# Start of the kernel: loads of the first chunk and x, first RMS-norm statistics from a token-major copy of x, and the step table of the first set

A Trainium2 kernel in Tile, reviewed for correctness before it was run.

## The reference

~~~python
import math
import jax, jax.numpy as jnp
from jax import lax
import numpy as np
D_MODEL = 2048
BATCH = 1
SEQ = 256
DEPTH = 2
N_MIXERS = 2
ATT_GROUPS = ((128, 1), (512, 4), (2048, 16))
N_GROUPS = len(ATT_GROUPS)
HEAD_DIM = 128
HEADS_PER_GROUP = D_MODEL // HEAD_DIM
ATT_WIDTH = HEADS_PER_GROUP * HEAD_DIM
A_IN_COLS = 3 * N_GROUPS * ATT_WIDTH + ATT_WIDTH
BLOCK = 128
N_BUCKETS = 32
MAX_DISTANCE = 2048
CONV_WIDTH = 31
CONV_CH = D_MODEL
B_IN_COLS = 3 * CONV_CH
EPS = 1e-6
N_A = (DEPTH + 1) // 2
N_B = DEPTH // 2
kernel_name = "hybrid_dilated_attn_conformer_conv"
def _rmsnorm(x, g):
    xf = x.astype(jnp.float32)
    y = xf * lax.rsqrt(jnp.mean(xf * xf, axis=-1, keepdims=True) + EPS) * g.astype(jnp.float32)
    return y.astype(x.dtype)
def _head_rms(t, g):
    tf = t.astype(jnp.float32)
    return tf * lax.rsqrt(jnp.mean(tf * tf, axis=-1, keepdims=True) + EPS) * g.astype(jnp.float32)
def _t5_bucket(dist):
    max_exact = N_BUCKETS // 2
    is_small = dist < max_exact
    ratio = jnp.log(jnp.maximum(dist, 1).astype(jnp.float32) / max_exact) / math.log(MAX_DISTANCE / max_exact)
    large = max_exact + (ratio * (N_BUCKETS - max_exact)).astype(jnp.int32)
    large = jnp.minimum(large, N_BUCKETS - 1)
    return jnp.where(is_small, dist, large)
def _dilated_window_attention(q, k, v, bias_table, window, dilation):
    B, S, H, Dh = q.shape
    steps = window // dilation
    L = S // dilation
    Lp = -(-L // BLOCK) * BLOCK
    nb = Lp // BLOCK
    def gather(t):
        t = t.reshape(B, L, dilation, H, Dh).transpose(0, 2, 1, 3, 4).reshape(B * dilation, L, H, Dh)
        t = jnp.pad(t, ((0, 0), (0, Lp - L), (0, 0), (0, 0)))
        return t.reshape(B * dilation, nb, BLOCK, H, Dh)
    def with_prev(t):
        prev = jnp.pad(t[:, :-1], ((0, 0), (1, 0), (0, 0), (0, 0), (0, 0)))
        return jnp.concatenate([prev, t], axis=2)
    qb = gather(q)
    kk = with_prev(gather(k))
    vv = with_prev(gather(v))
    s = jnp.einsum('bnqhd,bnkhd->bnhqk', qb, kk) * (Dh ** -0.5)
    qi = jnp.arange(BLOCK)[:, None] + BLOCK
    kj = jnp.arange(2 * BLOCK)[None, :]
    step = qi - kj
    in_window = (step >= 0) & (step <= steps)
    bucket = _t5_bucket(jnp.maximum(step, 0) * dilation)
    bias = bias_table.astype(jnp.float32)[bucket].transpose(2, 0, 1)
    blk_ok = (jnp.arange(nb)[:, None, None] > 0) | (kj[None] >= BLOCK)
    mask = in_window[None] & blk_ok
    s = jnp.where(mask[None, :, None], s + bias[None, None], -jnp.inf)
    m = jnp.max(s, axis=-1, keepdims=True)
    p = jnp.exp(s - m)
    l = jnp.sum(p, axis=-1, keepdims=True)
    o = jnp.einsum('bnhqk,bnkhd->bnqhd', p / l, vv)
    lse = (m + jnp.log(l))[..., 0].transpose(0, 1, 3, 2)
    o = o.reshape(B * dilation, Lp, H, Dh)[:, :L]
    o = o.reshape(B, dilation, L, H, Dh).transpose(0, 2, 1, 3, 4).reshape(B, S, H, Dh)
    lse = lse.reshape(B * dilation, Lp, H)[:, :L]
    lse = lse.reshape(B, dilation, L, H).transpose(0, 2, 1, 3).reshape(B, S, H)
    return o, lse
def _mixer_a(h, w_in, q_gain, k_gain, w_out, rel_bias):
    B, S, _ = h.shape
    proj = h @ w_in
    qkv = proj[..., :3 * N_GROUPS * ATT_WIDTH].reshape(B, S, N_GROUPS, 3, HEADS_PER_GROUP, HEAD_DIM)
    z = proj[..., 3 * N_GROUPS * ATT_WIDTH:]
    outs, lses = [], []
    for g, (window, dilation) in enumerate(ATT_GROUPS):
        q = _head_rms(qkv[:, :, g, 0], q_gain[g])
        k = _head_rms(qkv[:, :, g, 1], k_gain[g])
        v = qkv[:, :, g, 2].astype(jnp.float32)
        table = rel_bias[:, g * HEADS_PER_GROUP:(g + 1) * HEADS_PER_GROUP]
        o, lse = _dilated_window_attention(q, k, v, table, window, dilation)
        outs.append(o)
        lses.append(lse)
    w = jax.nn.softmax(jnp.stack(lses, axis=0), axis=0)
    o = jnp.sum(w[..., None] * jnp.stack(outs, axis=0), axis=0)
    y = o.reshape(B, S, ATT_WIDTH) * jax.nn.silu(z.astype(jnp.float32))
    return y.astype(h.dtype) @ w_out
def _mixer_b(h, w_in, b_in, conv_w, conv_b, ln_g, ln_b, w_out, b_out):
    proj = h @ w_in + b_in
    a, ga, z = jnp.split(proj, 3, axis=-1)
    u = a * jax.nn.sigmoid(ga)
    u = lax.conv_general_dilated(
        u, conv_w[:, None, :].astype(u.dtype), window_strides=(1,),
        padding=((CONV_WIDTH - 1, 0),), dimension_numbers=('NWC', 'WIO', 'NWC'),
        feature_group_count=CONV_CH) + conv_b
    uf = u.astype(jnp.float32)
    mu = jnp.mean(uf, axis=-1, keepdims=True)
    var = jnp.mean(jnp.square(uf - mu), axis=-1, keepdims=True)
    uf = (uf - mu) * lax.rsqrt(var + EPS) * ln_g.astype(jnp.float32) + ln_b.astype(jnp.float32)
    y = jax.nn.silu(uf) * jax.nn.silu(z.astype(jnp.float32))
    return y.astype(h.dtype) @ w_out + b_out
def setup_inputs(seed: int = 0) -> dict:
    key = jax.random.key(seed)
    ks = jax.random.split(key, 16)
    f32 = jnp.float32
    nrm = lambda k, shape, scale: jax.random.normal(k, shape, f32) * scale
    return {
        "x": nrm(ks[0], (BATCH, SEQ, D_MODEL), 1.0),
        "norm_g": 1.0 + nrm(ks[1], (DEPTH, D_MODEL), 0.02),
        "rel_bias": nrm(ks[2], (N_BUCKETS, N_GROUPS * HEADS_PER_GROUP), 0.3),
        "a_w_in": nrm(ks[3], (N_A, D_MODEL, A_IN_COLS), D_MODEL ** -0.5),
        "a_q_gain": 1.0 + nrm(ks[4], (N_A, N_GROUPS, HEAD_DIM), 0.02),
        "a_k_gain": 1.0 + nrm(ks[5], (N_A, N_GROUPS, HEAD_DIM), 0.02),
        "a_w_out": nrm(ks[6], (N_A, ATT_WIDTH, D_MODEL), ATT_WIDTH ** -0.5),
        "b_w_in": nrm(ks[7], (N_B, D_MODEL, B_IN_COLS), D_MODEL ** -0.5),
        "b_b_in": nrm(ks[8], (N_B, B_IN_COLS), 0.02),
        "b_conv_w": nrm(ks[9], (N_B, CONV_WIDTH, CONV_CH), CONV_WIDTH ** -0.5),
        "b_conv_b": nrm(ks[10], (N_B, CONV_CH), 0.02),
        "b_ln_g": 1.0 + nrm(ks[11], (N_B, CONV_CH), 0.02),
        "b_ln_b": nrm(ks[12], (N_B, CONV_CH), 0.02),
        "b_w_out": nrm(ks[13], (N_B, CONV_CH, D_MODEL), CONV_CH ** -0.5),
        "b_b_out": nrm(ks[14], (N_B, D_MODEL), 0.02),
    }
def reference(x, norm_g, rel_bias, a_w_in, a_q_gain, a_k_gain, a_w_out,
              b_w_in, b_b_in, b_conv_w, b_conv_b, b_ln_g, b_ln_b, b_w_out, b_b_out):
    for i in range(DEPTH):
        h = _rmsnorm(x, norm_g[i])
        j = i // N_MIXERS
        if i % N_MIXERS == 0:
            x = x + _mixer_a(h, a_w_in[j], a_q_gain[j], a_k_gain[j], a_w_out[j], rel_bias)
        else:
            x = x + _mixer_b(h, b_w_in[j], b_b_in[j], b_conv_w[j], b_conv_b[j],
                             b_ln_g[j], b_ln_b[j], b_w_out[j], b_b_out[j])
    return x
_drawn_inputs = setup_inputs
def setup_inputs(seed=0):
    import zlib
    import numpy as np
    out = dict(_drawn_inputs(seed))
    spreads = {}
    factors = {'norm_g': 4.993,
     'a_q_gain': 8.0,
     'a_k_gain': 8.0,
     'b_b_in': 5.621,
     'b_conv_b': 11.226,
     'b_ln_g': 28.649,
     'b_ln_b': 28.76,
     'b_b_out': 23.864}
    for name, (base, spread) in spreads.items():
        noise = np.random.default_rng([zlib.crc32(name.encode()), seed]).standard_normal(out[name].shape)
        drawn = base * np.exp(spread * noise) if base else spread * noise
        out[name] = __import__('jax').numpy.asarray(drawn.astype(out[name].dtype))
    for name, factor in factors.items():
        out[name] = (out[name] * factor).astype(out[name].dtype)
    return out
~~~

## The kernel before

This version passed the check below.

~~~python
import math
from contextlib import ExitStack
import numpy as np
import concourse.bass as bass
import concourse.tile as tile
from concourse import mybir
from concourse.masks import make_identity
from concourse._compat import with_exitstack
F32 = mybir.dt.float32
F32R = mybir.dt.float32r
AF = mybir.ActivationFunctionType
ALU = mybir.AluOpType
AX = mybir.AxisListType
P = 128
D = 2048
S = 256
KT = D // P
NH = 16
NG = 3
DILATION = (1, 4, 16)
WINDOW = (128, 512, 2048)
NSET = 8
CG = 5
TAPS = 31
EPS = 1e-6
NEG = -1.0e30
N_BUCKETS = 32
MAX_DISTANCE = 2048
V_G0, V_G1, V_QG, V_KG, V_BIN = 0, 16, 32, 35, 38
V_CB, V_LG, V_LB, V_BO, V_CW = 86, 102, 118, 134, 150
V_N = V_CW + KT * TAPS
V_HEAD = V_BIN
@with_exitstack
def hybrid_kernel(ctx: ExitStack, tc: tile.TileContext, x_perm, x_nat, vecs, rel, onehot, maskrow,
                  w_in, w_out, v_in, v_out, out):
    nc = tc.nc
    cpool = ctx.enter_context(tc.tile_pool(name="cpool", bufs=1))
    wpool = ctx.enter_context(tc.tile_pool(name="wpool", bufs=5))
    bpool = ctx.enter_context(tc.tile_pool(name="bpool", bufs=1))
    dram = ctx.enter_context(tc.tile_pool(name="dram", bufs=1, space=bass.MemoryType.DRAM))
    psum = ctx.enter_context(tc.tile_pool(name="psum", bufs=1, space=bass.MemoryType.PSUM))
    ctx.enter_context(tc.manual_schedule())
    def bank(tag, name, bufs):
        return psum.tile([P, 512], F32, tag=tag, name=name, bufs=bufs)
    def acc_tile(name):
        return bank("acc", name, 4)
    def t_tile(name):
        return bank("t", name, 2)
    N_A = NSET * CG * 8
    N_WO = N_A + 2 * KT
    N_VI = N_WO + 6 * KT
    N_ALL = N_VI + 2 * KT
    LEAD = 3
    steps = {}
    def at(n, fn, *args):
        steps.setdefault(n, []).append((fn, args))
    units, z_next = [], 0
    for j in range(KT):
        units += [2 * j, 2 * j + 1]
        if j % 2 and j > 2:
            units.append(32 + z_next)
            z_next += 1
    units += [32 + j for j in range(z_next, KT)]
    def source(n):
        if n < N_A:
            return w_in[n]
        if n < N_WO:
            return w_out[n - N_A]
        if n < N_VI:
            return v_in[2 * units[(n - N_WO) // 2] + (n - N_WO) % 2]
        return v_out[n - N_VI]
    def low_engine(n):
        if n < N_WO + 8:
            return nc.gpsimd if N_A + 3 <= n < N_A + 16 else nc.vector
        if n < N_VI - 3:
            return nc.gpsimd
        return nc.vector if n % 3 == 1 else nc.gpsimd
    staged = {}
    def stage(n, parts=1):
        raw = wpool.tile([P, 1024], F32, tag="raw", name=f"raw{n}")
        hi = wpool.tile([P, 1024], F32R, tag="hi", name=f"hi{n}")
        lo = wpool.tile([P, 1024], F32R, tag="lo", name=f"lo{n}")
        for p in range(parts):
            sl = slice(p * 1024 // parts, (p + 1) * 1024 // parts)
            nc.sync.dma_start(raw[:, sl], source(n)[:, sl])
            nc.scalar.copy(hi[:, sl], raw[:, sl])
            low_engine(n).tensor_tensor(lo[:, sl], raw[:, sl], hi[:, sl].bitcast(F32), op=ALU.subtract)
        staged[n] = hi, lo
    vec = cpool.tile([P, V_N], F32, name="vec")
    ident = cpool.tile([P, P], F32, name="ident")
    ones = cpool.tile([P, 1], F32, name="ones")
    nhalf = cpool.tile([P, 4], F32, name="nhalf")
    nc.gpsimd.memset(ones, 1.0)
    nc.gpsimd.memset(nhalf, -0.5)
    def rsqrt_mean(dst, src, count, n):
        nc.gpsimd.tensor_scalar(dst, src, 1.0 / count, EPS, op0=ALU.mult, op1=ALU.add)
        nc.gpsimd.tensor_tensor(dst, dst, nhalf[:, :n], op=ALU.pow)
    xh = bpool.tile([P, KT, S], F32R, tag="xh", name="xh")
    xl = bpool.tile([P, KT, S], F32R, tag="xl", name="xl")
    yh = bpool.tile([P, NH, S], F32R, tag="yh", name="yh")
    yl = bpool.tile([P, NH, S], F32R, tag="yl", name="yl")
    ph1 = ExitStack()
    apool = ph1.enter_context(tc.tile_pool(name="apool", bufs=1))
    r0 = cpool.tile([P, 2], F32, name="r0")
    nr0 = cpool.tile([P, 2], F32, name="nr0")
    gqk = cpool.tile([P, NG], F32, name="gqk")
    ssx = apool.tile([P, S], F32, name="ssx")
    def load_x(c):
        xr = apool.tile([P, 2, S], F32, tag=("sc", "pr")[c % 2], name=f"xr{c}", bufs=2)
        if c == 0:
            stage(0, 2)
            nc.sync.dma_start(xr[:, 0:1], x_perm[:, 0:1, :])
            nc.sync.dma_start(vec[:, :V_HEAD], vecs[:, :V_HEAD])
        else:
            nc.sync.dma_start(xr, x_perm[:, c * 2:(c + 1) * 2, :])
        for i in range(2):
            k = c * 2 + i
            if k == 1:
                nc.sync.dma_start(xr[:, 1:2], x_perm[:, 1:2, :])
            g0 = vec[:, V_G0 + k:V_G0 + k + 1]
            nc.scalar.activation(xh[:, k, :], xr[:, i, :], AF.Copy, scale=g0)
            nc.vector.scalar_tensor_tensor(xl[:, k, :], xr[:, i, :], g0, xh[:, k, :].bitcast(F32),
                                           op0=ALU.mult, op1=ALU.subtract)
        sq = apool.tile([P, 2, S], F32, tag="sq", name=f"xsq{c}", bufs=2)
        nc.gpsimd.tensor_tensor(sq, xr, xr, op=ALU.mult)
        if c == 0:
            nc.gpsimd.tensor_tensor(ssx, sq[:, 0], sq[:, 1], op=ALU.add)
        else:
            nc.gpsimd.tensor_tensor(sq[:, 0], sq[:, 0], sq[:, 1], op=ALU.add)
            nc.gpsimd.tensor_tensor(ssx, ssx, sq[:, 0], op=ALU.add)
    def warm_up():
        ps = t_tile("ps_warm")
        for i in range(16):
            nc.tensor.transpose(ps[:, (i % 4) * P:(i % 4 + 1) * P], ident, ident)
        e = cpool.tile([P, 4], F32, name="e_warm")
        nc.scalar.activation(e, nhalf, AF.Exp)
    def token_sums(ps, c0, src):
        for b in range(2):
            nc.tensor.matmul(ps[:, c0 + b:c0 + b + 1], lhsT=src[:, b * P:(b + 1) * P], rhs=ones, start=True, stop=True)
    def first_norm():
        ps = t_tile("ps_r0")
        token_sums(ps, 0, ssx)
        st = cpool.tile([P, 2], F32, name="st_r0")
        nc.vector.tensor_copy(st, ps[:, :2])
        rsqrt_mean(r0, st, D, 2)
        nc.gpsimd.tensor_scalar(nr0, r0, -1.0, 0.0, op0=ALU.mult, op1=ALU.add)
        nc.vector.scalar_tensor_tensor(gqk, vec[:, V_QG:V_QG + NG], P ** -0.5, vec[:, V_KG:V_KG + NG],
                                       op0=ALU.mult, op1=ALU.mult)
        nc.sync.dma_start(vec[:, V_HEAD:], vecs[:, V_HEAD:])
    btab = dram.tile([NH, 4096], F32, name="btab")
    brow = {}
    def bias_load(f):
        if f == 0:
            brow["rb"] = apool.tile([N_BUCKETS, NG * NH], F32, name="rb")
            nc.sync.dma_start(brow["rb"], rel)
            brow["oh"] = apool.tile([N_BUCKETS, 1024], F32, tag="bt", name="oh", bufs=2)
            brow["row"] = apool.tile([NH, 1024], F32, tag="bt", name="row", bufs=2)
            brow["oh_r"] = apool.tile([N_BUCKETS, 1024], F32R, tag="pp", name="oh_r", bufs=1)
        nc.sync.dma_start(brow["oh"], onehot[:, f * 1024:(f + 1) * 1024])
        nc.sync.dma_start(brow["row"], bass.AP(tensor=maskrow.tensor, offset=maskrow.offset + f * 1024,
                                               ap=[[0, NH], [1, 1024]]))
    def bias_split(f):
        if f == 0:
            brow["hi"] = apool.tile([N_BUCKETS, NG * NH], F32R, name="rb_hi")
            brow["lo"] = apool.tile([N_BUCKETS, NG * NH], F32R, name="rb_lo")
            nc.scalar.copy(brow["hi"], brow["rb"])
            nc.vector.tensor_tensor(brow["lo"], brow["rb"], brow["hi"].bitcast(F32), op=ALU.subtract)
        nc.scalar.copy(brow["oh_r"], brow["oh"])
    def bias_rows(f, half):
        ps = t_tile(f"ps_b{f}_{half}")
        for g, c0, c1 in (((0, 0, 512),), ((1, 0, 256), (2, 256, 512)))[half]:
            for i, part in enumerate(("hi", "lo")):
                nc.tensor.matmul(ps[:NH, c0:c1], lhsT=brow[part][:, g * NH:(g + 1) * NH],
                                 rhs=brow["oh_r"][:, half * 512 + c0:half * 512 + c1], start=i == 0, stop=i == 1)
        row = brow["row"][:, half * 512:(half + 1) * 512]
        nc.vector.tensor_tensor(row, ps[:NH, :], row, op=ALU.add)
    def bias_store(f):
        nc.sync.dma_start(btab[:, f * 1024:(f + 1) * 1024], brow["row"])
    for f in range(4):
        at(8 + 6 * f, bias_load, f)
        at(10 + 6 * f, bias_split, f)
        at(11 + 6 * f, bias_rows, f, 0)
        at(12 + 6 * f, bias_rows, f, 1)
        at(13 + 6 * f, bias_store, f)
    biases = {}
    def load_bias(head):
        bt = apool.tile([P, 2, 512], F32, tag="bt", name=f"bt{head}", bufs=2)
        base = btab[:, :]
        for f in range(4):
            src = bass.AP(tensor=base.tensor, offset=base.offset + head * 4096 + f * 1024,
                          ap=[[1, 64], [128, 8], [1, 64]])
            p0 = (f % 2) * 64
            nc.sync.dma_start(bt[p0:p0 + 64, f // 2, :].rearrange("p (s i) -> p s i", s=8), src)
        biases[head] = bt
    acc_a = {}
    def project(n):
        hi, lo = staged.pop(n)
        cg, kc = divmod(n, 8)
        if kc == 0:
            acc_a[cg] = [acc_tile(f"acc{cg}_{b}") for b in range(2)]
        acc = acc_a[cg]
        for i in range(2):
            k = kc * 2 + i
            wh, wl = hi[:, i * 512:(i + 1) * 512], lo[:, i * 512:(i + 1) * 512]
            for b in range(2):
                sl = slice(b * P, (b + 1) * P)
                nc.tensor.matmul(acc[b], lhsT=xh[:, k, sl], rhs=wh, start=k == 0, stop=False)
                nc.tensor.matmul(acc[b], lhsT=xl[:, k, sl], rhs=wh, start=False, stop=False)
                nc.tensor.matmul(acc[b], lhsT=xh[:, k, sl], rhs=wl, start=False, stop=k == KT - 1)
    class Set:
        pass
    sets = [Set() for _ in range(NSET)]
    for hs in range(NSET):
        sets[hs].qk, sets[hs].qn, sets[hs].rq, sets[hs].pq, sets[hs].pp = {}, {}, {}, {}, {}
        sets[hs].hs = hs
    def qk_sums(hs, g):
        acc = acc_a[hs * CG + g]
        for b in range(2):
            n = f"{hs}_{g}_{b}"
            sq = apool.tile([P, 4, P], F32, tag="sq", name=f"sq{n}", bufs=2)
            nc.scalar.activation(sq, acc[b].rearrange("p (c d) -> p c d", c=4), AF.Square, scale=r0[:, b:b + 1])
            ss = apool.tile([P, 4], F32, tag="ss", name=f"ss{n}", bufs=2)
            nc.vector.tensor_reduce(ss, sq, op=ALU.add, axis=AX.X)
            rq = apool.tile([P, 4], F32, tag="rq", name=f"rq{n}", bufs=2)
            rsqrt_mean(rq, ss, P, 4)
            nc.gpsimd.tensor_scalar(rq, rq, r0[:, b:b + 1], 0.0, op0=ALU.mult, op1=ALU.add)
            sets[hs].rq[g, b] = rq
    def qk_norm(hs, g):
        acc = acc_a.pop(hs * CG + g)
        for b in range(2):
            qn = apool.tile([P, 4, P], F32, tag="qn", name=f"qn{hs}_{g}_{b}", bufs=2)
            nc.vector.tensor_tensor(qn, acc[b].rearrange("p (c d) -> p c d", c=4),
                                    sets[hs].rq[g, b][:, :, None].to_broadcast([P, 4, P]), op=ALU.mult)
            sets[hs].qn[g, b] = qn
    def qk_turn(hs, g, b):
        ps = t_tile(f"psq{hs}_{g}_{b}").rearrange("p (c d) -> p c d", c=4)
        qn = sets[hs].qn.pop((g, b))
        for c in range(4):
            nc.tensor.transpose(ps[:, c, :], qn[:, c, :], ident)
        sets[hs].pq[g, b] = ps
    def qk_split(hs, g, b):
        if b == 0:
            sets[hs].qk[g] = apool.tile([P, 4, 2, S], F32R, tag="qk", name=f"qk{hs}_{g}", bufs=3)
        qk = sets[hs].qk[g]
        ps = sets[hs].pq.pop((g, b))
        sl = slice(b * P, (b + 1) * P)
        qh, ql, kh, kl = qk[:, 0:2, 0, sl], qk[:, 0:2, 1, sl], qk[:, 2:4, 0, sl], qk[:, 2:4, 1, sl]
        nc.scalar.copy(qh, ps[:, 0:2])
        nc.scalar.activation(kh, ps[:, 2:4], AF.Copy, scale=gqk[:, g:g + 1])
        nc.vector.tensor_tensor(ql, ps[:, 0:2], qh.bitcast(F32), op=ALU.subtract)
        nc.vector.scalar_tensor_tensor(kl, ps[:, 2:4], gqk[:, g:g + 1], kh.bitcast(F32), op0=ALU.mult, op1=ALU.subtract)
    def v_split(hs, part, width):
        acc = acc_a[hs * CG + 3 + part]
        out_ = []
        for b in range(2):
            vh = apool.tile([P, width], F32R, tag=f"vh{part}", name=f"vh{hs}_{part}_{b}", bufs=2)
            vl = apool.tile([P, width], F32R, tag=f"vl{part}", name=f"vl{hs}_{part}_{b}", bufs=2)
            nc.scalar.activation(vh, acc[b][:, :width], AF.Copy, scale=r0[:, b:b + 1])
            nc.vector.scalar_tensor_tensor(vl, acc[b][:, :width], r0[:, b:b + 1], vh.bitcast(F32),
                                           op0=ALU.mult, op1=ALU.subtract)
            out_.append((vh, vl))
        if part == 0:
            sets[hs].v01 = out_
        else:
            sets[hs].v2 = out_
    def z_take(hs):
        acc = acc_a.pop(hs * CG + 4)
        sets[hs].zs = []
        for b in range(2):
            zs = apool.tile([P, S], F32, tag="zs", name=f"zs{hs}_{b}", bufs=2)
            nc.scalar.activation(zs, acc[b][:, 256:512], AF.Copy, scale=r0[:, b:b + 1])
            sets[hs].zs.append(zs)
    def z_gate(hs, b):
        zs = sets[hs].zs[b]
        e = apool.tile([P, S], F32, tag="e", name=f"e{hs}_{b}", bufs=2)
        nc.scalar.activation(e, zs, AF.Exp, scale=-1.0)
        nc.vector.tensor_scalar(e, e, 1.0, None, op0=ALU.add)
        nc.vector.reciprocal(e, e)
        nc.vector.tensor_tensor(zs, zs, e, op=ALU.mult)
    class Unit:
        pass
    def scores(u):
        sl = slice(u.b * P, (u.b + 1) * P)
        u.ps = bank("s", f"s{u.n}", 1)
        u.py = t_tile(f"sy{u.n}").rearrange("p (g c k) -> p g c k", g=2, c=2)
        q, k = u.set.qk[0][:, u.h], u.set.qk[0][:, 2 + u.h]
        for n, (i, j) in enumerate(((0, 0), (0, 1), (1, 0))):
            nc.tensor.matmul(u.ps[:, :S], lhsT=q[:, i, sl], rhs=k[:, j, :], start=n == 0, stop=n == 2)
        for g in range(2):
            q, k = u.set.qk[1 + g][:, u.h], u.set.qk[1 + g][:, 2 + u.h]
            nc.tensor.matmul(u.py[:, g], lhsT=q[:, 0, sl], rhs=k[:, :, sl], start=True, stop=False, skip_group_check=True)
            nc.tensor.matmul(u.py[:, g, 0, :], lhsT=q[:, 1, sl], rhs=k[:, 0, sl], start=False, stop=True,
                             skip_group_check=True)
    def softmax(u):
        sc = apool.tile([P, 512], F32, tag="sc", name=f"sc{u.n}", bufs=2)
        u.m = apool.tile([P, 4], F32, tag="m", name=f"m{u.n}", bufs=4)
        bias = biases[u.head][:, u.b, :].rearrange("p (s i) -> p s i", s=8)[:, :, ::-1]
        s8 = sc.rearrange("p (s i) -> p s i", s=8)
        s4 = sc[:, S:].rearrange("p (g k) -> p g k", g=2)
        nc.vector.tensor_tensor(s8[:, 0:4], u.ps[:, :S].rearrange("p (s i) -> p s i", s=4), bias[:, 0:4], op=ALU.add)
        nc.vector.tensor_tensor(s8[:, 4:8].rearrange("p (g s) i -> p g s i", g=2),
                                u.py[:, :, 0, :].rearrange("p g (s i) -> p g s i", s=2),
                                bias[:, 4:8].rearrange("p (g s) i -> p g s i", g=2), op=ALU.add)
        nc.vector.tensor_tensor(s4, s4, u.py[:, :, 1, :], op=ALU.add)
        nc.vector.tensor_reduce(u.m[:, 1:2], sc, op=ALU.max, axis=AX.X, negate=True)
        u.pr = apool.tile([P, 4, P], F32, tag="pr", name=f"pr{u.n}", bufs=2)
        nc.scalar.activation(u.pr.rearrange("p a b -> p (a b)"), sc, AF.Exp, bias=u.m[:, 1:2], accum_out=u.m[:, 2:3])
    def weigh(u):
        nc.vector.reciprocal(u.m[:, 3:4], u.m[:, 2:3])
        pr = u.pr.rearrange("p a b -> p (a b)")
        nc.gpsimd.tensor_scalar(pr, pr, u.m[:, 3:4], 0.0, op0=ALU.mult, op1=ALU.add)
    def turn(u):
        u.pt = t_tile(f"pt{u.n}").rearrange("p (c q) -> p c q", c=4)
        for c in range(4):
            nc.tensor.transpose(u.pt[:, c, :], u.pr[:, c, :], ident)
    def split(u):
        if u.b == 0:
            u.set.pp[u.h] = apool.tile([P, 4, 4, P], F32R, tag="pp", name=f"pp{u.n}", bufs=1)
        pp = u.set.pp[u.h]
        hi, lo = pp[:, :, 1 + u.b, :], pp[:, :, 3 * u.b, :]
        nc.scalar.copy(hi, u.pt)
        nc.vector.tensor_tensor(lo, u.pt, hi.bitcast(F32), op=ALU.subtract)
    def values(st, h):
        pp, v01, v2 = st.pp.pop(h), st.v01, st.v2
        st.po = bank("o", f"o{st.hs}_{h}", 1)
        po = st.po
        cs = slice(h * P, (h + 1) * P)
        for i in range(2):
            vh, vl = v01[i]
            for n, (w, m) in enumerate(((vh, pp[:, i, 1:3, :]), (vh, pp[:, i, 0:4:3, :]), (vl, pp[:, i, 1:3, :]))):
                nc.tensor.matmul(po[:, P:3 * P], lhsT=w[:, cs], rhs=m, start=i == 0 and n == 0, stop=False,
                                 skip_group_check=True)
        for b in range(2):
            q0 = (1 + b) * P
            for i, ((vh, vl), col) in enumerate(((v01[b], 2 + h), (v2[b], h))):
                cs = slice(col * P, (col + 1) * P)
                nc.tensor.matmul(po[:, 2 * b * P:2 * (b + 1) * P], lhsT=vh[:, cs], rhs=pp[:, 2 + i, 2 * b:2 * b + 2, :],
                                 start=False, stop=False, skip_group_check=True)
                nc.tensor.matmul(po[:, q0:q0 + P], lhsT=vl[:, cs], rhs=pp[:, 2 + i, 1 + b, :],
                                 start=False, stop=i == 1, skip_group_check=True)
    def gated(st, h):
        po = st.po.rearrange("p (c q) -> p c q", c=4)
        xs = apool.tile([P, 2, P], F32, tag="xs", name=f"xs{st.hs}_{h}", bufs=1)
        st.y = apool.tile([P, 2, P], F32, tag="y", name=f"y{st.hs}_{h}", bufs=2)
        nc.scalar.copy(xs, po[:, 0:4:3, :])
        nc.vector.tensor_tensor(st.y, po[:, 1:3, :], xs, op=ALU.add)
        nc.vector.tensor_tensor(st.y, st.y, st.gz[:, h, :, :], op=ALU.mult)
    def y_split(st, h):
        head = 2 * st.hs + h
        src = st.y.rearrange("p b (f i) -> p (b f) i", f=2)
        hi = yh[:, head, :].rearrange("p (i f) -> p f i", f=4)
        lo = yl[:, head, :].rearrange("p (i f) -> p f i", f=4)
        nc.scalar.copy(hi, src)
        nc.vector.tensor_tensor(lo, src, hi.bitcast(F32), op=ALU.subtract)
    def z_turn(hs):
        ps = bank("o", f"pz{hs}", 1) if hs == NSET - 1 else t_tile(f"pz{hs}")
        sets[hs].pz = ps.rearrange("p (h b q) -> p h b q", h=2, b=2)
        for h in range(2):
            for b in range(2):
                nc.tensor.transpose(sets[hs].pz[:, h, b, :], sets[hs].zs[b][:, h * P:(h + 1) * P], ident)
    def z_put(hs):
        sets[hs].gz = apool.tile([P, 2, 2, P], F32, tag="gz", name=f"gz{hs}", bufs=1)
        nc.scalar.copy(sets[hs].gz, sets[hs].pz)
    for hs in range(NSET):
        n0 = hs * CG * 8
        last = hs == NSET - 1
        for h in range(2):
            at(n0 + 34 + 2 * h, load_bias, 2 * hs + h)
        for g in range(NG):
            e = n0 + g * 8 + 7
            if e == 7:
                at(e + 1, first_norm)
                at(e + 2, qk_sums, hs, g)
            else:
                at(e + 1, qk_sums, hs, g)
            at(e + 3, qk_norm, hs, g)
            late = 2 * (hs > 0 and g == 0)
            at(e + late + 4, qk_turn, hs, g, 0)
            at(e + late + 5, qk_split, hs, g, 0)
            at(e + 3 * late // 2 + 5, qk_turn, hs, g, 1)
            at(e + 3 * late // 2 + 6, qk_split, hs, g, 1)
        at(n0 + 32, v_split, hs, 0, 512)
        e = n0 + 39
        at(e + 1 - last, v_split, hs, 1, 256)
        at(e + 1 - last, z_take, hs)
        at(e + 2 + last, z_gate, hs, 0)
        at(e + 3 + 2 * last, z_gate, hs, 1)
        for i in range(4):
            u = Unit()
            u.set, u.h, u.b, u.head, u.n = sets[hs], i // 2, i % 2, 2 * hs + i // 2, f"{hs}_{i}"
            t = e + 1 + 2 * i if last else e + 3 + 3 * i
            for dt, fn in ((0, scores), (1, softmax), (2, weigh), (3, turn), (4, split)):
                at(t + dt, fn, u)
            if u.b == 1:
                at(t + 5, values, sets[hs], u.h)
                at(t + 6, gated, sets[hs], u.h)
                at(t + 7, y_split, sets[hs], u.h)
        at(e + 4 + 2 * last, z_turn, hs)
        at(e + 5 + 2 * last, z_put, hs)
    oacc = {}
    def project_out(n, n0, mh, ml, tag):
        hi, lo = staged.pop(n)
        m = n - n0
        if m < KT:
            if m == 0:
                oacc["w"] = [acc_tile(f"{tag}w{i}") for i in range(4)]
            for ct in range(8):
                acc = oacc["w"][ct // 2][:, (ct % 2) * S:(ct % 2 + 1) * S]
                wh, wl = hi[:, ct * P:(ct + 1) * P], lo[:, ct * P:(ct + 1) * P]
                nc.tensor.matmul(acc, lhsT=wh, rhs=mh[:, m, :], start=m == 0 and ct % 2 == 0, stop=False,
                                 skip_group_check=True)
                nc.tensor.matmul(acc, lhsT=wh, rhs=ml[:, m, :], start=False, stop=False, skip_group_check=True)
                nc.tensor.matmul(acc, lhsT=wl, rhs=mh[:, m, :], start=False, stop=m == KT - 1, skip_group_check=True)
                oacc[ct] = acc
        else:
            ct, half = 8 + (m - KT) // 2, m % 2
            if half == 0:
                oacc[ct] = acc_tile(f"{tag}{ct}")[:, :S]
            products(oacc[ct], hi, lo, half, mh, ml)
    def products(acc, hi, lo, half, mh, ml):
        for i in range(8):
            k = half * 8 + i
            wh, wl = hi[:, i * P:(i + 1) * P], lo[:, i * P:(i + 1) * P]
            nc.tensor.matmul(acc, lhsT=wh, rhs=mh[:, k, :], start=k == 0, stop=False)
            nc.tensor.matmul(acc, lhsT=wh, rhs=ml[:, k, :], start=False, stop=False)
            nc.tensor.matmul(acc, lhsT=wl, rhs=mh[:, k, :], start=False, stop=k == KT - 1)
    f = Set()
    def load_residual():
        f.x1 = bpool.tile([P, KT, S], F32, tag="xh", name="x1")
        for q in range(4):
            at(N_A + 1 + 2 * q, nc.sync.dma_start, f.x1[:, q * 4:(q + 1) * 4, :], x_nat[:, q * 4:(q + 1) * 4, :])
    def open_second():
        ph1.close()
        f.pool = ctx.enter_context(tc.tile_pool(name="fpool", bufs=1))
        f.hh = f.pool.tile([P, KT, S], F32R, name="hh")
        f.hl = f.pool.tile([P, KT, S], F32R, name="hl")
        f.gate = f.pool.tile([P, KT, S], F32, name="gate")
        f.d = bpool.tile([P, KT, S], F32, tag="xl", name="d")
        f.ss1 = f.pool.tile([P, S], F32, name="ss1")
        f.r1 = f.pool.tile([P, S], F32, name="r1")
        f.mu = f.pool.tile([P, S], F32, name="mu")
        f.usum = f.pool.tile([P, S], F32, name="usum")
        f.dsum = f.pool.tile([P, S], F32, name="dsum")
        f.qsum = f.pool.tile([P, S], F32, name="qsum")
    def residual(ct):
        nc.vector.tensor_tensor(f.x1[:, ct, :], oacc.pop(ct), f.x1[:, ct, :], op=ALU.add)
    def square_sum(ct):
        if ct == 0:
            nc.scalar.activation(f.ss1, f.x1[:, ct, :], AF.Square)
            return
        sq = f.pool.tile([P, S], F32, tag="sq1", name=f"sq1_{ct}", bufs=2)
        nc.scalar.activation(sq, f.x1[:, ct, :], AF.Square)
        (nc.vector if ct == KT - 1 else nc.gpsimd).tensor_tensor(f.ss1, f.ss1, sq, op=ALU.add)
    def h_split(ct):
        g1 = vec[:, V_G1 + ct:V_G1 + ct + 1]
        nc.scalar.activation(f.hh[:, ct, :], f.x1[:, ct, :], AF.Copy, scale=g1)
        nc.vector.scalar_tensor_tensor(f.hl[:, ct, :], f.x1[:, ct, :], g1, f.hh[:, ct, :].bitcast(F32),
                                       op0=ALU.mult, op1=ALU.subtract)
    at(N_A, load_residual)
    at(N_A + 14, open_second)
    for ct in range(KT):
        if ct < 8:
            at(N_A + KT - 1, residual, ct)
            at(N_A + KT + ct // 2, h_split, ct)
            at(N_A + KT + ct // 2, square_sum, ct)
        else:
            e = N_A + KT + 2 * (ct - 8) + 1
            at(e, residual, ct)
            at(e, h_split, ct)
            at(e, square_sum, ct)
    def spread(ps, c0, col):
        for b in range(2):
            nc.tensor.matmul(ps[:, c0 + b * P:c0 + (b + 1) * P], lhsT=col[:, b:b + 1].to_broadcast([P, P]), rhs=ident,
                             start=True, stop=True)
    def r1_sums():
        f.ps = acc_tile("ps_r1")
        token_sums(f.ps, 0, f.ss1)
        st = f.pool.tile([P, 2], F32, name="st_r1")
        nc.vector.tensor_copy(st, f.ps[:, :2])
        f.rc = f.pool.tile([P, 2], F32, name="rc_r1")
        rsqrt_mean(f.rc, st, D, 2)
    def r1_spread():
        spread(f.ps, S, f.rc)
        nc.scalar.copy(f.r1, f.ps[:, S:2 * S])
    at(N_WO, r1_sums)
    at(N_WO + 1, r1_spread)
    acc_b = {}
    def project_b(n):
        hi, lo = staged.pop(n)
        i, half = divmod(n - N_WO, 2)
        if half == 0:
            acc_b[units[i]] = acc_tile(f"b{units[i]}")[:, :S]
        products(acc_b[units[i]], hi, lo, half, f.hh, f.hl)
    line = []
    HALF_J = 6
    clock = [0.0]
    def busy(us):
        clock[0] += us
    def run_line(now):
        clock[0] = max(clock[0], now)
        while line and clock[0] < now + 2.64:
            cost, fn, args = line.pop(0)[1:]
            fn(*args)
            busy(cost)
    def glu_gate(j):
        f.tg = f.pool.tile([P, S], F32, tag="tg", name=f"tg{j}", bufs=2)
        nc.vector.tensor_tensor(f.tg, acc_b.pop(2 * j + 1), f.r1, op=ALU.mult)
        bg = V_BIN + 16 + j
        nc.scalar.activation(f.tg, f.tg, AF.Sigmoid, bias=vec[:, bg:bg + 1])
        busy(0.34)
    def glu_value(j):
        f.ta = f.pool.tile([P, S], F32, tag="ta", name=f"ta{j}", bufs=2)
        nc.vector.tensor_tensor(f.ta, acc_b.pop(2 * j), f.r1, op=ALU.mult)
        busy(0.34)
    def glu(j):
        u = f.pool.tile([P, TAPS - 1 + S], F32, tag="u", name=f"u{j}", bufs=3)
        nc.gpsimd.memset(u[:, :TAPS - 1], 0.0)
        nc.vector.scalar_tensor_tensor(u[:, TAPS - 1:], f.ta, vec[:, V_BIN + j:V_BIN + j + 1], f.tg,
                                       op0=ALU.add, op1=ALU.mult)
        busy(0.4)
        if j == 0:
            conv_line(j, u)
        else:
            at(f.n + 1, conv_line, j, u)
    def conv_line(j, u):
        c = []
        cw = V_CW + j * TAPS
        before = [i for i, x in enumerate(line) if x[0] == ("merge", j - 2)]
        first = (("first", j), 0.0, conv_first, (j, u, cw, c))
        if before:
            line.insert(before[0] + 1, first)
        else:
            conv_first(j, u, cw, c)
        for t in range(2, TAPS):
            line.append((("tap", j), 0.4, conv_tap, (u, cw, c, t)))
        line.append((("merge", j), 0.7, conv_merge, (j, c)))
    def conv_first(j, u, cw, c):
        tags = (("s", "o"), ("t", "t"))[j % 2]
        c += [bank(tags[i], f"c{j}_{i}", 2 if tags[i] == "t" else 1)[:, :S] for i in range(2)]
        nc.scalar.activation(c[0], u[:, 0:S], AF.Identity, scale=vec[:, cw:cw + 1], bias=vec[:, V_CB + j:V_CB + j + 1])
        nc.scalar.activation(c[1], u[:, 1:1 + S], AF.Copy, scale=vec[:, cw + 1:cw + 2])
    def conv_tap(u, cw, c, t):
        nc.vector.scalar_tensor_tensor(c[t % 2], u[:, t:t + S], vec[:, cw + t:cw + t + 1], c[t % 2],
                                       op0=ALU.mult, op1=ALU.add)
    def conv_merge(j, c):
        half = f.pool.tile([P, S], F32, tag="half", name=f"half{j}", bufs=2)
        if j <= HALF_J:
            nc.scalar.copy(half, c[1])
        else:
            nc.vector.tensor_tensor(half, c[1], f.mu, op=ALU.subtract)
        nc.vector.tensor_tensor(f.d[:, j, :], c[0], half, op=ALU.add)
        if j == 0:
            nc.gpsimd.tensor_copy(f.usum, f.d[:, 0, :])
        elif j < HALF_J:
            nc.gpsimd.tensor_tensor(f.usum, f.usum, f.d[:, j, :], op=ALU.add)
            if j == HALF_J - 1:
                at(f.n + 2, mid_sums)
                at(f.n + 4, mid_spread)
        elif j == HALF_J:
            nc.vector.tensor_tensor(f.d[:, :j + 1, :], f.d[:, :j + 1, :], f.mu[:, None, :].to_broadcast([P, j + 1, S]),
                                    op=ALU.subtract)
            busy(2.2)
            at(f.n + 1, gather, 0)
            at(f.n + 2, gather, j)
            for i in range(1, j):
                at(f.n + 2 + 4 * i, gather, i)
        else:
            gather(j)
            if j == KT - 1:
                at(f.n + 1, ln_sums)
    def mid_sums():
        f.ps = acc_tile("ps_mid")
        token_sums(f.ps, 0, f.usum)
        f.mc = f.pool.tile([P, 2], F32, name="mc")
        nc.vector.tensor_scalar(f.mc, f.ps[:, :2], 1.0 / (HALF_J * P), None, op0=ALU.mult)
    def mid_spread():
        spread(f.ps, S, f.mc)
        nc.scalar.copy(f.mu, f.ps[:, S:2 * S])
    def gather(j):
        d = f.d[:, j, :]
        eng = nc.vector if j == KT - 1 else nc.gpsimd
        if j == 0:
            nc.scalar.activation(f.qsum, d, AF.Square)
            return
        sq = f.pool.tile([P, S], F32, tag="sq1", name=f"lsq{j}", bufs=2)
        nc.scalar.activation(sq, d, AF.Square)
        eng.tensor_tensor(f.qsum, f.qsum, sq, op=ALU.add)
        if j == HALF_J:
            nc.gpsimd.tensor_copy(f.dsum, d)
        elif j > HALF_J:
            eng.tensor_tensor(f.dsum, f.dsum, d, op=ALU.add)
    def ln_sums():
        f.ps = acc_tile("ps_ln")
        token_sums(f.ps, 0, f.dsum)
        token_sums(f.ps, 2, f.qsum)
        st = f.pool.tile([P, 4], F32, name="st_ln")
        nc.vector.tensor_scalar(st, f.ps[:, :4], 1.0 / D, None, op0=ALU.mult)
        vv = f.pool.tile([P, 2], F32, name="vv")
        nc.vector.tensor_tensor(vv, st[:, :2], st[:, :2], op=ALU.mult)
        nc.vector.tensor_tensor(vv, st[:, 2:4], vv, op=ALU.subtract)
        f.rn = f.pool.tile([P, 4], F32, name="rn")
        rsqrt_mean(f.rn[:, :2], vv, 1, 2)
        nc.vector.scalar_tensor_tensor(f.rn[:, 2:4], st[:, :2], -1.0, f.rn[:, :2], op0=ALU.mult, op1=ALU.mult)
        at(f.n + 1, ln_spread)
    def ln_spread():
        ps = t_tile("ps_rn")
        spread(ps, 0, f.rn[:, 0:2])
        spread(ps, S, f.rn[:, 2:4])
        f.rnb = f.pool.tile([P, 2, S], F32, name="rnb")
        nc.scalar.copy(f.rnb.rearrange("p a b -> p (a b)"), ps)
        f.bh = bpool.tile([P, KT, S], F32R, tag="yh", name="bh")
        f.bl = bpool.tile([P, KT, S], F32R, tag="yl", name="bl")
        for q in range(KT // 2):
            t = max(f.n + 1 + q, N_VI + 2 * q - 8)
            for dt, fn in enumerate((norm, norm_silu, norm_gate, norm_high, norm_low)):
                at(t + dt, fn, q)
    def norm(q):
        js = slice(2 * q, 2 * q + 2)
        uq = f.d[:, js, :]
        for i in range(2):
            nc.vector.tensor_tensor(uq, uq, f.rnb[:, i:i + 1, :].to_broadcast([P, 2, S]), op=(ALU.mult, ALU.add)[i])
    def norm_silu(q):
        for j in (2 * q, 2 * q + 1):
            nc.scalar.activation(f.d[:, j, :], f.d[:, j, :], AF.Silu, scale=vec[:, V_LG + j:V_LG + j + 1],
                                 bias=vec[:, V_LB + j:V_LB + j + 1])
    def norm_gate(q):
        js = slice(2 * q, 2 * q + 2)
        nc.vector.tensor_tensor(f.d[:, js, :], f.d[:, js, :], f.gate[:, js, :], op=ALU.mult)
    def norm_high(q):
        js = slice(2 * q, 2 * q + 2)
        nc.scalar.copy(f.bh[:, js, :], f.d[:, js, :])
    def norm_low(q):
        js = slice(2 * q, 2 * q + 2)
        nc.vector.tensor_tensor(f.bl[:, js, :], f.d[:, js, :], f.bh[:, js, :].bitcast(F32), op=ALU.subtract)
    def z_scale(j):
        nc.vector.tensor_tensor(f.gate[:, j, :], acc_b.pop(32 + j), f.r1, op=ALU.mult)
        busy(0.34)
    def z_silu(j):
        nc.scalar.activation(f.gate[:, j, :], f.gate[:, j, :], AF.Silu, bias=vec[:, V_BIN + 32 + j:V_BIN + 33 + j])
    def add_bias(j):
        nc.scalar.activation(f.x1[:, j, :], f.x1[:, j, :], AF.Identity, bias=vec[:, V_BO + j:V_BO + j + 1])
    glu_end = 0
    for i, un in enumerate(units):
        e = N_WO + 2 * i + 1
        if un >= 32:
            at(e + (i < len(units) - 1), z_scale, un - 32)
        elif un % 2 == 0:
            at(e + 1, glu_value, un // 2)
        else:
            late = 0 if un == 1 else 1
            at(e + late, glu_gate, un // 2)
            at(e + late + 1, glu, un // 2)
            glu_end = e + late + 1
    for i, un in enumerate(units):
        e = N_WO + 2 * i + 1
        if un >= 32:
            j = un - 32
            at(max(e + 2, glu_end + 2 + j // 2), z_silu, j)
    for j in range(KT):
        at(N_WO + 12 + 3 * j, add_bias, j)
    def store(ct):
        o = f.pool.tile([P, S], F32, tag="ob", name=f"ob{ct}", bufs=8)
        nc.vector.tensor_tensor(o, oacc.pop(ct), f.x1[:, ct, :], op=ALU.add)
        if ct == KT - 1:
            nc.sync.dma_start(out[ct], o)
        else:
            at(f.n + 1, nc.sync.dma_start, out[ct], o)
    for ct in range(KT):
        if ct < 8:
            at(N_VI + KT - 1, store, ct)
        else:
            at(N_VI + KT + 2 * (ct - 8) + 1, store, ct)
    make_identity(nc, ident)
    warm_up()
    load_x(0)
    for n in range(1, LEAD):
        load_x(n)
        stage(n)
    for n in range(N_ALL):
        f.n = n
        if n + LEAD < N_ALL:
            if n + LEAD < 8:
                load_x(n + LEAD)
            stage(n + LEAD)
        if n < N_A:
            project(n)
        elif n < N_WO:
            project_out(n, N_A, yh, yl, "wo")
        elif n < N_VI:
            project_b(n)
        else:
            project_out(n, N_VI, f.bh, f.bl, "vo")
        for fn, args in steps.pop(n, ()):
            fn(*args)
        if N_WO <= n:
            run_line(2.64 * (n - N_WO))
def _bucket(dist):
    half = N_BUCKETS // 2
    d = np.maximum(dist, 1).astype(np.float32)
    ratio = np.log(d / np.float32(half)).astype(np.float32) / np.float32(math.log(MAX_DISTANCE / half))
    large = half + (ratio * np.float32(N_BUCKETS - half)).astype(np.int32)
    return np.where(dist < half, dist, np.minimum(large, N_BUCKETS - 1))
def _bias_constants():
    onehot = np.zeros((N_BUCKETS, 4, 8, 128), np.float32)
    mask = np.full((4, 8, 128), NEG, np.float32)
    for f in range(4):
        for s in range(8):
            g = 0 if s < 4 else 1 if s < 6 else 2
            fk = s if s < 4 else 2 * (f // 2) + s % 2
            dil, win = DILATION[g], WINDOW[g]
            for j in range(127):
                dist = 4 * (j - 63) + f - fk
                if dist >= 0 and dist % dil == 0 and dist <= win:
                    mask[f, s, j] = 0.0
                    onehot[int(_bucket(np.array(dist))), f, s, j] = 1.0
    return onehot.reshape(N_BUCKETS, 4096), mask.reshape(1, 4096)
def _tiles(w):
    c = w.shape[1] // P
    return w.reshape(2, 8, P, c, P).transpose(3, 0, 2, 1, 4).reshape(c, 2, P, 1024)
def _out_chunks(w):
    rows = w[:, :1024].reshape(KT, P, 1024)
    return np.concatenate([rows, _tiles(w[:, 1024:]).reshape(KT, P, 1024)])
def kernel(**inputs):
    import concourse.bacc as _bacc
    import concourse.tile as _tile
    from concourse.bass_utils import run_bass_kernel_spmd as _run
    a = {k: np.asarray(v) for k, v in inputs.items()}
    x = a["x"][0]
    arrays = {}
    arrays["x_perm"] = x.reshape(64, 4, KT, P).transpose(3, 2, 1, 0).reshape(P, KT, S)
    arrays["x_nat"] = x.reshape(S, KT, P).transpose(2, 1, 0)
    def cols(v):
        return v.reshape(-1, P).T
    arrays["vecs"] = np.concatenate([
        cols(a["norm_g"][0]), cols(a["norm_g"][1]), a["a_q_gain"][0].T, a["a_k_gain"][0].T,
        cols(a["b_b_in"][0]), cols(a["b_conv_b"][0]), cols(a["b_ln_g"][0]), cols(a["b_ln_b"][0]),
        cols(a["b_b_out"][0]),
        a["b_conv_w"][0].reshape(TAPS, KT, P).transpose(2, 1, 0).reshape(P, KT * TAPS)], axis=1)
    arrays["rel"] = a["rel_bias"]
    arrays["onehot"], arrays["maskrow"] = _bias_constants()
    w = a["a_w_in"][0].reshape(D, 10, NSET, 2 * P)
    order = [0, 1, 3, 4, 6, 7, 2, 5, 8, 9]
    w = np.stack([w[:, o] for o in order], axis=2)
    w = w.reshape(8, 2, P, NSET, CG, 512).transpose(3, 4, 0, 2, 1, 5)
    arrays["w_in"] = w.reshape(NSET * CG * 8, P, 1024)
    arrays["w_out"] = _out_chunks(a["a_w_out"][0])
    vi = a["b_w_in"][0].reshape(D, 3, KT, P)
    ag = vi[:, :2].transpose(0, 2, 1, 3).reshape(D, 2 * D)
    arrays["v_in"] = _tiles(np.concatenate([ag, vi[:, 2].reshape(D, D)], axis=1)).reshape(96, P, 1024)
    arrays["v_out"] = _out_chunks(a["b_w_out"][0])
    arrays = {k: np.ascontiguousarray(v) for k, v in arrays.items()}
    nc = _bacc.Bacc("TRN2", target_bir_lowering=False, num_devices=1)
    args = [nc.dram_tensor(k, v.shape, mybir.dt.from_np(v.dtype), kind="ExternalInput").ap() for k, v in arrays.items()]
    args.append(nc.dram_tensor("out_t", (KT, P, S), F32, kind="ExternalOutput").ap())
    with _tile.TileContext(nc) as tc:
        hybrid_kernel(tc, *args)
    r = _run(nc, [arrays], core_ids=[0])
    got = np.asarray(r.results[0]["out_t"])
    return np.ascontiguousarray(got.reshape(D, S).T)[None]
~~~

## The change

The change shortens the start of the kernel. The first weight chunk, the gains and the first x tiles are loaded over two DMA queues, and the PE warm-up is issued after those loads. The sum of squares for the first RMS norm moves off GpSimd and the PE: a token-major copy `x_tok` is loaded in four pieces, and ScalarE squares each piece with `accum_out` into `ssx`, so each token's sum lands on its own partition. The first eight chunks run their matmuls product by product so that the PE can begin before the low parts are ready. The first bias-table steps and the first head group move a few steps later to make room.

~~~diff
--- before.py
+++ after.py
@@ -30,9 +30,9 @@
 V_CB, V_LG, V_LB, V_BO, V_CW = 86, 102, 118, 134, 150
 V_N = V_CW + KT * TAPS
 V_HEAD = V_BIN
 @with_exitstack
-def hybrid_kernel(ctx: ExitStack, tc: tile.TileContext, x_perm, x_nat, vecs, rel, onehot, maskrow,
+def hybrid_kernel(ctx: ExitStack, tc: tile.TileContext, x_perm, x_tok, x_nat, vecs, rel, onehot, maskrow,
                   w_in, w_out, v_in, v_out, out):
     nc = tc.nc
     cpool = ctx.enter_context(tc.tile_pool(name="cpool", bufs=1))
     wpool = ctx.enter_context(tc.tile_pool(name="wpool", bufs=5))
@@ -75,18 +75,23 @@
         if n < N_VI - 3:
             return nc.gpsimd
         return nc.vector if n % 3 == 1 else nc.gpsimd
     staged = {}
-    def stage(n, parts=1):
+    def new_chunk(n):
         raw = wpool.tile([P, 1024], F32, tag="raw", name=f"raw{n}")
         hi = wpool.tile([P, 1024], F32R, tag="hi", name=f"hi{n}")
         lo = wpool.tile([P, 1024], F32R, tag="lo", name=f"lo{n}")
-        for p in range(parts):
-            sl = slice(p * 1024 // parts, (p + 1) * 1024 // parts)
-            nc.sync.dma_start(raw[:, sl], source(n)[:, sl])
-            nc.scalar.copy(hi[:, sl], raw[:, sl])
-            low_engine(n).tensor_tensor(lo[:, sl], raw[:, sl], hi[:, sl].bitcast(F32), op=ALU.subtract)
         staged[n] = hi, lo
+        return raw, hi, lo
+    def stage(n):
+        raw, hi, lo = new_chunk(n)
+        nc.sync.dma_start(raw, source(n))
+        if n < 8:
+            xr = load_x(n)
+        nc.scalar.copy(hi, raw)
+        if n < 8:
+            split_x(n, xr)
+        low_engine(n).tensor_tensor(lo, raw, hi.bitcast(F32), op=ALU.subtract)
     vec = cpool.tile([P, V_N], F32, name="vec")
     ident = cpool.tile([P, P], F32, name="ident")
     ones = cpool.tile([P, 1], F32, name="ones")
     nhalf = cpool.tile([P, 4], F32, name="nhalf")
@@ -101,34 +106,41 @@
     yl = bpool.tile([P, NH, S], F32R, tag="yl", name="yl")
     ph1 = ExitStack()
     apool = ph1.enter_context(tc.tile_pool(name="apool", bufs=1))
     r0 = cpool.tile([P, 2], F32, name="r0")
-    nr0 = cpool.tile([P, 2], F32, name="nr0")
     gqk = cpool.tile([P, NG], F32, name="gqk")
-    ssx = apool.tile([P, S], F32, name="ssx")
+    ssx = cpool.tile([P, 2, 2], F32, name="ssx")
+    def x_split(k, xr):
+        g0 = vec[:, V_G0 + k:V_G0 + k + 1]
+        nc.scalar.activation(xh[:, k, :], xr, AF.Copy, scale=g0)
+        nc.vector.scalar_tensor_tensor(xl[:, k, :], xr, g0, xh[:, k, :].bitcast(F32), op0=ALU.mult, op1=ALU.subtract)
+    def load_first():
+        xr = apool.tile([P, 2, S], F32, tag="sc", name="xr0", bufs=2)
+        nc.scalar.dma_start(vec[:, :V_HEAD], vecs[:, :V_HEAD])
+        raw, hi, lo = new_chunk(0)
+        for i in range(2):
+            sl = slice(i * 512, (i + 1) * 512)
+            nc.sync.dma_start(raw[:, sl], source(0)[:, sl])
+            nc.scalar.dma_start(xr[:, i:i + 1], x_perm[:, i:i + 1, :])
+        warm_up()
+        for i in range(2):
+            sl = slice(i * 512, (i + 1) * 512)
+            nc.scalar.copy(hi[:, sl], raw[:, sl])
+            x_split(i, xr[:, i, :])
+            nc.vector.tensor_tensor(lo[:, sl], raw[:, sl], hi[:, sl].bitcast(F32), op=ALU.subtract)
     def load_x(c):
         xr = apool.tile([P, 2, S], F32, tag=("sc", "pr")[c % 2], name=f"xr{c}", bufs=2)
-        if c == 0:
-            stage(0, 2)
-            nc.sync.dma_start(xr[:, 0:1], x_perm[:, 0:1, :])
-            nc.sync.dma_start(vec[:, :V_HEAD], vecs[:, :V_HEAD])
-        else:
-            nc.sync.dma_start(xr, x_perm[:, c * 2:(c + 1) * 2, :])
+        nc.sync.dma_start(xr, x_perm[:, c * 2:(c + 1) * 2, :])
+        return xr
+    def split_x(c, xr):
         for i in range(2):
-            k = c * 2 + i
-            if k == 1:
-                nc.sync.dma_start(xr[:, 1:2], x_perm[:, 1:2, :])
-            g0 = vec[:, V_G0 + k:V_G0 + k + 1]
-            nc.scalar.activation(xh[:, k, :], xr[:, i, :], AF.Copy, scale=g0)
-            nc.vector.scalar_tensor_tensor(xl[:, k, :], xr[:, i, :], g0, xh[:, k, :].bitcast(F32),
-                                           op0=ALU.mult, op1=ALU.subtract)
-        sq = apool.tile([P, 2, S], F32, tag="sq", name=f"xsq{c}", bufs=2)
-        nc.gpsimd.tensor_tensor(sq, xr, xr, op=ALU.mult)
-        if c == 0:
-            nc.gpsimd.tensor_tensor(ssx, sq[:, 0], sq[:, 1], op=ALU.add)
-        else:
-            nc.gpsimd.tensor_tensor(sq[:, 0], sq[:, 0], sq[:, 1], op=ALU.add)
-            nc.gpsimd.tensor_tensor(ssx, ssx, sq[:, 0], op=ALU.add)
+            x_split(c * 2 + i, xr[:, i, :])
+    def load_tokens(i):
+        xt = apool.tile([P, D // 2], F32, tag="bt", name=f"xt{i}", bufs=2)
+        nc.sync.dma_start(xt, x_tok[i])
+        at(f.n + 2, token_squares, i, xt)
+    def token_squares(i, xt):
+        nc.scalar.activation(xt, xt, AF.Square, accum_out=ssx[:, i % 2, i // 2:i // 2 + 1])
     def warm_up():
         ps = t_tile("ps_warm")
         for i in range(16):
             nc.tensor.transpose(ps[:, (i % 4) * P:(i % 4 + 1) * P], ident, ident)
@@ -137,14 +149,11 @@
     def token_sums(ps, c0, src):
         for b in range(2):
             nc.tensor.matmul(ps[:, c0 + b:c0 + b + 1], lhsT=src[:, b * P:(b + 1) * P], rhs=ones, start=True, stop=True)
     def first_norm():
-        ps = t_tile("ps_r0")
-        token_sums(ps, 0, ssx)
         st = cpool.tile([P, 2], F32, name="st_r0")
-        nc.vector.tensor_copy(st, ps[:, :2])
+        nc.vector.tensor_tensor(st, ssx[:, :, 0], ssx[:, :, 1], op=ALU.add)
         rsqrt_mean(r0, st, D, 2)
-        nc.gpsimd.tensor_scalar(nr0, r0, -1.0, 0.0, op0=ALU.mult, op1=ALU.add)
         nc.vector.scalar_tensor_tensor(gqk, vec[:, V_QG:V_QG + NG], P ** -0.5, vec[:, V_KG:V_KG + NG],
                                        op0=ALU.mult, op1=ALU.mult)
         nc.sync.dma_start(vec[:, V_HEAD:], vecs[:, V_HEAD:])
     btab = dram.tile([NH, 4096], F32, name="btab")
@@ -176,13 +185,13 @@
         nc.vector.tensor_tensor(row, ps[:NH, :], row, op=ALU.add)
     def bias_store(f):
         nc.sync.dma_start(btab[:, f * 1024:(f + 1) * 1024], brow["row"])
     for f in range(4):
-        at(8 + 6 * f, bias_load, f)
-        at(10 + 6 * f, bias_split, f)
-        at(11 + 6 * f, bias_rows, f, 0)
-        at(12 + 6 * f, bias_rows, f, 1)
-        at(13 + 6 * f, bias_store, f)
+        at(10 + 5 * f, bias_load, f)
+        at(12 + 5 * f, bias_split, f)
+        at(13 + 5 * f, bias_rows, f, 0)
+        at(14 + 5 * f, bias_rows, f, 1)
+        at(15 + 5 * f, bias_store, f)
     biases = {}
     def load_bias(head):
         bt = apool.tile([P, 2, 512], F32, tag="bt", name=f"bt{head}", bufs=2)
         base = btab[:, :]
@@ -198,16 +207,18 @@
         cg, kc = divmod(n, 8)
         if kc == 0:
             acc_a[cg] = [acc_tile(f"acc{cg}_{b}") for b in range(2)]
         acc = acc_a[cg]
+        order = [(b, p) for b in range(2) for p in range(3)]
+        if n < 8:
+            order.sort(key=lambda x: x[1])
         for i in range(2):
             k = kc * 2 + i
             wh, wl = hi[:, i * 512:(i + 1) * 512], lo[:, i * 512:(i + 1) * 512]
-            for b in range(2):
+            for b, p in order:
                 sl = slice(b * P, (b + 1) * P)
-                nc.tensor.matmul(acc[b], lhsT=xh[:, k, sl], rhs=wh, start=k == 0, stop=False)
-                nc.tensor.matmul(acc[b], lhsT=xl[:, k, sl], rhs=wh, start=False, stop=False)
-                nc.tensor.matmul(acc[b], lhsT=xh[:, k, sl], rhs=wl, start=False, stop=k == KT - 1)
+                nc.tensor.matmul(acc[b], lhsT=(xl if p == 1 else xh)[:, k, sl], rhs=wl if p == 2 else wh,
+                                 start=k == 0 and p == 0, stop=k == KT - 1 and p == 2)
     class Set:
         pass
     sets = [Set() for _ in range(NSET)]
     for hs in range(NSET):
@@ -368,12 +379,11 @@
             at(n0 + 34 + 2 * h, load_bias, 2 * hs + h)
         for g in range(NG):
             e = n0 + g * 8 + 7
             if e == 7:
-                at(e + 1, first_norm)
-                at(e + 2, qk_sums, hs, g)
-            else:
-                at(e + 1, qk_sums, hs, g)
+                at(e + 3, first_norm)
+                e += 3
+            at(e + 1, qk_sums, hs, g)
             at(e + 3, qk_norm, hs, g)
             late = 2 * (hs > 0 and g == 0)
             at(e + late + 4, qk_turn, hs, g, 0)
             at(e + late + 5, qk_split, hs, g, 0)
@@ -670,19 +680,17 @@
             at(N_VI + KT - 1, store, ct)
         else:
             at(N_VI + KT + 2 * (ct - 8) + 1, store, ct)
     make_identity(nc, ident)
-    warm_up()
-    load_x(0)
+    load_first()
     for n in range(1, LEAD):
-        load_x(n)
         stage(n)
     for n in range(N_ALL):
         f.n = n
         if n + LEAD < N_ALL:
-            if n + LEAD < 8:
-                load_x(n + LEAD)
             stage(n + LEAD)
+            if 5 <= n < 9:
+                load_tokens(n - 5)
         if n < N_A:
             project(n)
         elif n < N_WO:
             project_out(n, N_A, yh, yl, "wo")
@@ -727,8 +735,9 @@
     a = {k: np.asarray(v) for k, v in inputs.items()}
     x = a["x"][0]
     arrays = {}
     arrays["x_perm"] = x.reshape(64, 4, KT, P).transpose(3, 2, 1, 0).reshape(P, KT, S)
+    arrays["x_tok"] = x.reshape(64, 4, D).transpose(1, 0, 2).reshape(2, P, 2, D // 2).transpose(2, 0, 1, 3).reshape(4, P, D // 2)
     arrays["x_nat"] = x.reshape(S, KT, P).transpose(2, 1, 0)
     def cols(v):
         return v.reshape(-1, P).T
     arrays["vecs"] = np.concatenate([
~~~

## The check

The check is the build for the chip, then a run in the instruction-level simulator with its race detector on. The run must end, and the outputs must be finite and agree with the reference within bounds. The ways it can end:

A. it passes
B. a data race: two accesses to the same memory (SBUF, PSUM or DRAM) that nothing orders, a PSUM bank conflict among them
C. a semaphore race: a wait that different increments can meet, or an increment or clear that is not ordered with a wait and can change what the wait sees
D. deadlock or hang: instructions wait on each other for ever, whether the build finds the cycle, the simulator stops, or the run times out
E. NaN or inf turns up in an output or on the way
F. wrong values: finite, but they differ from the reference by more than the check allows
G. a read of memory that was never written or still holds another tile's data, or an access out of bounds
H. the build refuses the kernel: no space, an operand or instruction that the hardware rules do not allow, or a check of the builder such as low-precision accumulation
I. the chip stops the program with an error

## The review, before the run

**Accumulation order in `project`.** For n < 8 the stable sort gives (0,0), (1,0), (0,1), (1,1), (0,2), (1,2). `start=k == 0 and p == 0` is the first write of each `acc[b]`, and `stop` falls on p == 2 of the last k. The two accumulators are separate 2 KiB tiles. By the Trainium skill's PSUM page, a starting matmul clears the bits of its own bank only, so interleaving them is safe.

**x and weight loading.** `stage(n)` loads `raw` and `xr`, then splits both. Chunk n is staged three iterations before `project(n)` reads `xh[:, 2n]` and `xh[:, 2n+1]`. The `sc` and `pr` tags alternate with two slots each, and every `xr` is consumed in the same call. `load_first` fills `vec[:, :V_HEAD]` before `x_split` reads g0. These are safe.

**Layout of `x_tok`.** Piece i is half i//2 of token block i%2, in the same permuted token order as `x_perm`. This matches `ssx[:, i % 2, i // 2:i // 2 + 1]`, so summing over the last index gives one sum per token. `accum_out` overwrites its column, as in `softmax`. This is safe.

**PSUM tag `t`.** For set 0, `bias_rows` runs at 13, 14, 18, 19, 23, 24, 28 and 29. The transposes and their splits run at 14–16, 19–21 and 27–29. No more than two tiles are live in code order. `qk_norm` of group 0 at 13 frees its `acc` tiles before group 2 needs them at 16.

**Bias rows.** At 15, 20 and 25, `bias_store(f)` is entered before `bias_load(f+1)`, so the old row is stored before it is overwritten. The last store, at 30, precedes `load_bias` at 34.

**Slots of tag `bt`.** Two slots serve xt0..xt3, then `oh` and `row`.
- xt2 is loaded in iteration 7, before that iteration's steps run `token_squares(0)`. xt3 stands the same way to `token_squares(1)`.
- `row` at step 10 needs the slot of xt3.
- Followed engine by engine, the SP queue stalls until ScalarE reaches the square. ScalarE needs only `raw10`, `raw11` or `raw13`, which are earlier on SP. There is no cycle unless slots are handed out in strict code order across engines.

**`ssx`: least trusted.** `load_tokens(n - 5)` runs for n = 5..8 and calls `at(f.n + 2, token_squares, i, xt)`. The squares therefore land at steps 7, 8, 9 and 10.

`first_norm` is entered by `at(e + 3, first_norm)` with e = 7, which is also step 10. `at` appends to a list and the main loop runs that list in order. `first_norm` was entered while the tables were built; `token_squares(3)` is appended only in iteration 8.

Step 10 therefore runs `bias_load(0)`, then `first_norm`, then `token_squares(3)`. When `nc.vector.tensor_tensor(st, ssx[:, :, 0], ssx[:, :, 1], op=ALU.add)` is issued, three of the four columns have writers. `ssx[:, 1, 1]` has none.

The dependency tracking then makes the late square wait for this read, so nothing repairs the order and no race is reported. The tile already has its slot from earlier writes, so the build has no reason to object.

`ssx` is a `cpool` tile in memory that nothing used before, so the simulator supplies NaN. `st[:, 1]` becomes NaN, then `r0[:, 1]` through `rsqrt_mean`, then all q, k, v and z of token block 1. The failure shows at the VectorE add or shortly after. Entering the norm at step 11, with the group's later steps moved along, would close it.

The cause is a read of unwritten bytes. Because such bytes hold NaN rather than being refused, a NaN report is slightly more likely than a report of the read itself.

Chances: A 3%, B 2%, C 1%, D 9%, E 44%, F 3%, G 36%, H 2%, I 0%.

Forecast: E.

## The result

The version read memory that it had not written, or went out of bounds.

~~~text
RuntimeError: Attempt to read data for sbuf tensor ssx_86 (id: 16) accessed memory that's partially uninitialized
~~~

## The repair

A later version passed the same check. Against the failing version:

~~~diff
--- before.py
+++ after.py
@@ -688,8 +688,8 @@
         f.n = n
         if n + LEAD < N_ALL:
             stage(n + LEAD)
-            if 5 <= n < 9:
-                load_tokens(n - 5)
+            if 4 <= n < 8:
+                load_tokens(n - 4)
         if n < N_A:
             project(n)
         elif n < N_WO:
~~~

## Why

The new `first_norm` reads all four columns of `ssx` before the fourth has been written.

The steps are lists keyed by chunk number. `at` does `steps.setdefault(n, []).append((fn, args))`, and the main loop runs a list in the order in which it was filled: `for fn, args in steps.pop(n, ()):`.

`first_norm` is entered while the tables are built. For set 0 and group 0, e is 7, so `at(e + 3, first_norm)` puts it in the list of step 10.

The squares are entered later, from inside the main loop. `if 5 <= n < 9:` with `load_tokens(n - 5)` gives piece 0 at n = 5, piece 1 at 6, piece 2 at 7 and piece 3 at 8. Each call does `at(f.n + 2, token_squares, i, xt)`, so the four squares land in steps 7, 8, 9 and 10.

Piece 3 therefore shares step 10 with `first_norm`. It is appended during trip 8, long after `first_norm` was entered, and so it stands behind it.

`token_squares` writes `ssx[:, i % 2, i // 2:i // 2 + 1]`. By the time of `first_norm`, pieces 0, 1 and 2 have written `ssx[:, 0, 0]`, `ssx[:, 1, 0]` and `ssx[:, 0, 1]`. Piece 3 owns `ssx[:, 1, 1]`, which has no earlier writer.

The line `nc.vector.tensor_tensor(st, ssx[:, :, 0], ssx[:, :, 1], op=ALU.add)` is the only reader of `ssx`, and its second operand takes in that column. Three columns written and one not agrees with what the tool reports: "sbuf tensor ssx_86 (id: 16) accessed memory that's partially uninitialized". Nothing was left for dependency tracking to repair: in code order the write comes after the read, so at most the write waits for the read.

The repair changes two lines: `if 4 <= n < 8:` and `load_tokens(n - 4)`. Pieces 0 to 3 are now loaded at n = 4 to 7 and squared at steps 6 to 9. Every column has its writer at least a full step before `first_norm` at step 10.

The earlier range is what cures the fault. The change of the argument keeps the pieces numbered 0 to 3. This is a cure and not a silencing: no fill was added, and the value that `first_norm` needs is now there.

The repair also moves the last use of `xt3` to step 9, ahead of `bias_load` in step 10, which takes slots of the same `bt` tag. The message does not concern that.

The other parts of the change are untouched by the repair and passed with it: the second DMA queue, the order of products in `project`, the shifted bias steps and the layout of `x_tok`.

The failing run stopped at this read.

## On a chip

By the code it would do harm: `r0[:, 1]` would be formed from the sum of squares over half of each token's features plus whatever that SBUF column held, and it scales q, k, v and z of the second token block in every set. Nothing shown says what SBUF holds at the start or that a chip would object, so the likely result is wrong or non-finite output with no error; this was not run on a chip.

## The review in hindsight

The review found the fault. It counted the squares to steps 7, 8, 9 and 10, saw that `first_norm` was entered while the tables were built and so runs ahead of `token_squares(3)`, and named `ssx[:, 1, 1]` as the column without a writer.

It chose another letter, E, while giving G 36%. The step that went wrong is "Because such bytes hold NaN rather than being refused, a NaN report is slightly more likely than a report of the read itself." That took it as more likely that a read of unwritten bytes goes through and shows as a NaN later. The run refused the read itself. The review's own order of events had the read of the unwritten column ahead of any NaN in `st`, and its own sentence "The cause is a read of unwritten bytes" names class G.

Its remedy, entering the norm at step 11 with the group's later steps moved along, would also put the last square first; it was not run. Its worry over slots of `bt` is partly answered by the repaired version. There `xt2` and `xt3` are still loaded ahead of the squares of `xt0` and `xt1` in the same trip, and that version passed.

## What to carry to other kernels

Where work is put into step lists and run in order of entry, two entries at the same step are ordered by when they were entered, not by what they need. When a producer is entered from inside the main loop and its consumer beforehand, compute the step of the last producer and require it to be strictly earlier than the consumer's. When a sum is split into pieces with one column each, check that every column has its writer before the combining read. In the simulator such a read can be reported itself, before any NaN reaches an output.
